# A change to a kernel

A Trainium2 kernel in raw Bass. Each change is traced through the code before it is run; then its result is given, and at the end why.

## The inputs

From the reference program:

~~~python
D_MODEL = 1024
BATCH = 1
SEQ = 512
DEPTH = 2
DEC_BATCH = 1
DEC_SEQ = 32
PAST_LEN = 128
CHUNK = 64
HEAD_DIM = 64
A_HEADS = 4
A_PREV_CHUNKS = 8
A_BAND = A_PREV_CHUNKS * CHUNK
A_REL_CLIP = 128
B_HEADS = 8
B_NOPE = 64
B_ROPE = 32
B_V = 64
B_Q_RANK = 384
B_KV_RANK = 256
ROPE_THETA = 10000.0
MLA_SCALE = (B_NOPE + B_ROPE) ** -0.5
Q_BLOCK = 128
C_HEADS = 4
C_KV_HEADS = 2
C_GROUP = C_HEADS // C_KV_HEADS
C_WINDOW = 128
C_BAND = (C_WINDOW // CHUNK) * CHUNK
T5_BUCKETS = 32
T5_MAX_DIST = 128
A_WIDTH = A_HEADS * HEAD_DIM
B_WIDTH = B_HEADS * B_V
C_WIDTH = C_HEADS * HEAD_DIM
MIX_WIDTH = A_WIDTH + B_WIDTH + C_WIDTH
IN_SIZES = (A_WIDTH, A_WIDTH, A_WIDTH, B_Q_RANK, B_KV_RANK, B_ROPE, C_WIDTH, C_KV_HEADS * HEAD_DIM, C_KV_HEADS * HEAD_DIM)
IN_WIDTH = sum(IN_SIZES)
IN_OFFSETS = tuple(int(o) for o in np.cumsum(IN_SIZES)[:-1])
FFN_HIDDEN = 2816
FFN_RESIDUAL = 0.5
EPS = 1e-6
NEG = -1e30
F32 = jnp.float32
kernel_name = 'hybrid_streaming_encoder_step'
~~~

The reference program's inputs, by name, type and shape:

~~~text
x_prompt: float32 [1, 512, 1024]
x_sample: float32 [1, 32, 1024]
cache_a_k: float32 [2, 1, 128, 4, 64]
cache_a_v: float32 [2, 1, 128, 4, 64]
cache_b_ckv: float32 [2, 1, 128, 256]
cache_b_krope: float32 [2, 1, 128, 32]
cache_c_k: float32 [2, 1, 128, 2, 64]
cache_c_v: float32 [2, 1, 128, 2, 64]
ffn1_norm: float32 [2, 1024]
ffn1_w_gu: float32 [2, 1024, 5632]
ffn1_w_down: float32 [2, 2816, 1024]
mix_norm: float32 [2, 1024]
w_in: float32 [2, 1024, 1952]
a_rel_bias: float32 [2, 257, 4]
b_q_norm: float32 [2, 384]
b_kv_norm: float32 [2, 256]
b_w_uq: float32 [2, 384, 8, 96]
b_w_uk: float32 [2, 256, 8, 64]
b_w_uv: float32 [2, 256, 8, 64]
c_sinks: float32 [2, 4]
t5_bias: float32 [32, 4]
w_out: float32 [2, 1024, 1024]
ffn2_norm: float32 [2, 1024]
ffn2_w_gu: float32 [2, 1024, 5632]
ffn2_w_down: float32 [2, 2816, 1024]
final_norm: float32 [1024]
~~~

## The kernel

This version passes the check below. Parts that the changes do not touch are left out, as marked.

~~~python
import math
from contextlib import ExitStack
import numpy as np
import concourse.bass as bass
from concourse import mybir
DEPTH, D, F = 2, 1024, 2816
SEQ, SAMPLE, PAST = 512, 32, 128
T = SEQ + SAMPLE
TK = T + PAST
HALF = T // 2
KHALF = TK // 2
P = 128
KD = D // P
NH = F // P
CHUNK = 64
CONSTS = 3 * P + CHUNK
HD = 64
AH, BH, CH, CKV = 4, 8, 4, 2
NOPE, ROPE = 64, 32
RQ, RKV = 384, 256
KQ, KKV = RQ // P, RKV // P
CLIP = 128
EPS = 1e-6
NEG = -1e30
MLA_SCALE = (NOPE + ROPE) ** -0.5
QK_SCALE = HD ** -0.5
UP_CHUNKS = 2 * NH
DOWN_SPLIT = (8, 7, 7)
DOWN_CHUNKS = KD * len(DOWN_SPLIT)
WIN_CHUNKS = 16
OUT_CHUNKS = KD
UP1 = 0
DOWN1 = UP1 + UP_CHUNKS
WIN = DOWN1 + DOWN_CHUNKS
WOUT = WIN + WIN_CHUNKS
UP2 = WOUT + OUT_CHUNKS
DOWN2 = UP2 + UP_CHUNKS
CHUNKS = DOWN2 + DOWN_CHUNKS
J_UP1, J_DOWN1 = 0, UP_CHUNKS
J_WIN = J_DOWN1 + KD
J_OUT = J_WIN + WIN_CHUNKS
J_UP2 = J_OUT + KD
J_DOWN2 = J_UP2 + UP_CHUNKS
JOBS = J_DOWN2 + KD
RAW, SPLIT, PAIRS, LEAD = 2, 4, 4, 3
STREAM = DEPTH * CHUNKS + LEAD
assert (STREAM - 1) % RAW == 0 and CHUNKS % SPLIT == 0 and JOBS % PAIRS == 0 and UP_CHUNKS % 4 == 0
W_CQ, W_CKV, W_KR, W_AV, W_CV, W_AK, W_AQ, W_CQC, W_CK = 0, 3, 5, 6, 8, 9, 11, 13, 15
G_MIX, G_FFN2, G_NEXT, G_Q, G_KV, GAINS = 0, KD, 2 * KD, 3 * KD, 3 * KD + KQ, 3 * KD + KQ + KKV
A_W, C_W = 4 * P, 2 * P + 1
S_W = SAMPLE + PAST
BIAS_A, BIAS_C = 0, AH * A_W
BIAS_SA = BIAS_C + CH * C_W
BIAS_SC = BIAS_SA + S_W
BIAS_W = BIAS_SC + S_W + 1
UQ_TILES = BH
M_UQ, M_UV, M_UK = 0, KQ * UQ_TILES * P, KQ * UQ_TILES * P + KKV * BH * HD
MLA_W = M_UK + KKV * 4 * P
QT = SEQ // P
ITEMS_AC = [(t, g, h) for t in range(QT) for g in "AC" for h in range(4)] + [(QT, g, 0) for g in "AC"]
ITEMS_B = [(t, "B", h) for t in range(QT) for h in range(BH)] + [(QT, "B", h) for h in (0, 4)]
ITEMS = ITEMS_AC + ITEMS_B
NI = len(ITEMS)
FIRST_B = len(ITEMS_AC)
GROUPS = 2 * (QT + 1)
S_RING, T_RING, P_RING = 3, 2, 3
TR_LAG, PV_LAG = 3, 4
LAGS = PV_LAG
assert S_RING == TR_LAG and (NI - 1) % S_RING < 2
def item_group(n):
    t, g, _ = ITEMS[n]
    return t + (QT + 1) * (g == "B")
def group_end(n):
    return item_group(n) if n + 1 == NI or item_group(n + 1) != item_group(n) else None
def place_in_group(n):
    return n - min(m for m in range(NI) if item_group(m) == item_group(n))
def by_vector(n):
    return n % 2 == 0 or ITEMS[n][0] == QT
def copies(n, vector):
    return sum(1 for i in range(n + 1) if by_vector(i) == vector)
WIN_FIRST = 8
WIN_PREPS = [("kv_sum", 0), ("q_sum", 0), ("key_rope", 0)] + [("value_rows", i) for i in range(QT + 1)]
WIN_SLOTS = [("job", c) for c in range(WIN_FIRST)]
for _i, _prep in enumerate(WIN_PREPS):
    WIN_SLOTS += [("job", WIN_FIRST + _i), _prep]
PREPS = len(WIN_SLOTS) - WIN_CHUNKS
assert len(WIN_SLOTS) % PAIRS == 0 and PREPS == QT + 4
def preps_until(slot):
    return sum(1 for kind, _ in WIN_SLOTS[:slot + 1] if kind != "job")
EXTRA_B = ([("uq", h, half) for h in range(BH) for half in range(2)] + [("uv", i, 0) for i in range(QT + 2)]
           + [("uk", k, half) for k in range(BH // 2) for half in range(2)])
EXTRA_OUT = [("out", m, half) for m in range(KD) for half in range(2)]
EXTRA = EXTRA_B + EXTRA_OUT
FIRST_OUT = len(EXTRA_B)
PER_CHUNK = 4
AT_END = 4
EXTRA_AT = (list(range(1, 1 + FIRST_OUT)) + list(range(FIRST_B + PV_LAG + 1, FIRST_B + PV_LAG + 1 + len(EXTRA_OUT) - AT_END))
            + list(range(NI, NI + AT_END)))
EXTRA_OF = {n: e for e, n in enumerate(EXTRA_AT)}
assert len(EXTRA_AT) == len(EXTRA)
def ends_chunk(e):
    return e >= FIRST_OUT and (e - FIRST_OUT) % PER_CHUNK == PER_CHUNK - 1
def extras_signalled(e):
    return sum(1 for i in range(e + 1) if not ends_chunk(i))
def extra_by_vector(e):
    return EXTRA[e][0] in ("uq", "out")
def extras_read(e, vector):
    return sum(1 for i in range(e + 1) if extra_by_vector(i) == vector)
def key_range(n):
    t, g, _ = ITEMS[n]
    first = max(0, t - 1) if g == "C" else 0
    return first * P, (t + 1 - first) * P
def score_width(n):
    t, g, _ = ITEMS[n]
    return (S_W if t == QT else key_range(n)[1]) + (g == "C")
def key_tiles(n):
    return 2 if ITEMS[n][0] == QT else key_range(n)[1] // P
def encoder_program(nc, x_in, w_stream, w_mla, gains_in, first_gain, tables_in, bias_in, consts_in,
                    ckv_cache_t, kr_cache_t, ak_cache_t, ck_cache_t, v_cache, rolls, outs):
    f32, f32r = mybir.dt.float32, mybir.dt.float32r
    ALU, ACT, AX = mybir.AluOpType, mybir.ActivationFunctionType, mybir.AxisListType.X
    y_out, ak_out, av_out, ckv_out, kr_out, ck_out, cv_out = outs
    with ExitStack() as ctx:
        def sb(name, shape, dt=f32, stack=ctx):
            return stack.enter_context(nc.sbuf_tensor(name, shape, dt))
        def sem(name):
            return ctx.enter_context(nc.semaphore(name))
# ... lines 128 to 145 left out
            xg_hi = sb("xg_hi", [P, KD, T], f32r, a)
            xg_lo = sb("xg_lo", [P, KD, T], f32r, a)
# ... lines 148 to 158 left out
                kb = sb("kb", [P, BH, TK], f32, e)
# ... lines 160 to 163 left out
            kr = sb("kr", [P, TK], f32, a)
# ... lines 165 to 177 left out
        sb("place_of_h", [P, max(2 * NH * T, 4 * T + 3 * TK + (QT + 2) * 3 * P + BIAS_W + max(KQ * T + M_UK, BH * TK)
                                 + MLA_W - M_UK + T + (KKV + 1) * TK + P_RING * 2 * 512 + (QT + 2) * BH * HD)])
        def qb(h, columns):
            part, tile = divmod(h, BH // 2)
            return q_place[:, part, KD // 2 + tile, columns]
        banks = ctx.enter_context(nc.psum_tensor("banks", [P, 8, 512], f32))
        def pair(j, width=HALF):
            q = j % PAIRS
            return banks[:, 2 * q:2 * q + 2, 0:width]
        def halves(ap):
            return ap.rearrange("p (a b) -> p a b", a=2)
        S_BANKS, T_BANKS, O_BANK, X_BANKS = (0, 1, 2), (4, 5), 6, (3, 7)
        def extra_bank(e):
            return X_BANKS[e % 2]
# ... lines 192 to 198 left out
        xg_hi_set, xg_set = sem("xg_hi_set"), sem("xg_set")
# ... lines 200 to 211 left out
        keys_set = sem("keys_set")
# ... lines 213 to 218 left out
        extra_done = sem("extra_done")
# ... lines 220 to 226 left out
        copied_act, copied_dve = sem("copied_act"), sem("copied_dve")
        head_done = sem("head_done")
        o_hi_set, o_set = sem("o_hi_set"), sem("o_set")
        y_gained, y_stored = sem("y_gained"), sem("y_stored")
        y_set = [sem(f"y_set{m}") for m in range(KD)]
        LATE_Y = (5, 6, 7)
        NORMS = 3
        SPLIT_AFTER_HI = {1: 0, 3: 1}
        EARLY = 5
        TABLES = 7 * 16
        PL = {output_done: KD // 2, lo_split: CHUNKS, hi_split: CHUNKS, chunk_used: CHUNKS, result_read: JOBS, xg_hi_set: 3 * KD,
# ... lines 238 to 247 left out
        INIT = {lo_split: RAW, chunk_used: SPLIT, result_read: PAIRS, xg_hi_set: KD, xg_set: KD,
                sq_one: EARLY - 1, sq_sum: EARLY + 1}
        def nth(s, l, k):
            return l * PL[s] + (k + INIT.get(s, 0))
        def alone(eng):
            eng.wait_ge(const_loaded, 16)
# ... lines 254 to 271 left out
        def _(act):
            def split_hi(l, c, i=0):
                w = chunk_width(c)
                act.wait_ge(raw_loaded[c % RAW], l * (16 * CHUNKS // RAW) + (i * (4 // RAW * 16) + (c // RAW + 1) * 16))
                act.wait_ge(chunk_used, nth(chunk_used, l, i * 4 + (c + 1 - SPLIT)))
                nc.scalar.activation(w_hi[c % SPLIT][:, 0:w], raw[c % RAW][:, 0:w], ACT.Copy).then_inc(hi_split, 1)
            def root(l, k):
                act.wait_ge(norm_summed, nth(norm_summed, l, k + 1))
                nc.scalar.activation(halves(rstd[:, :]), pair(3), ACT.Sqrt, bias=epsb[:, 0:1], scale=1.0 / D).then_inc(rms_set, 1)
            def gained_hi(l, m, job, column):
                act.wait_ge(result_read, nth(result_read, l, job + m + 1))
                nc.scalar.activation(xg_hi[:, m, :], x[:, m, :], ACT.Copy, scale=column).then_inc(xg_hi_set, 1)
            def up_steps(l, which, c0, i):
                for s in range(4):
                    split_hi(l, c0 + s + LEAD, i)
                    if s % 2 == 0:
                        job = (J_UP2 if which else J_UP1) + s
                        act.wait_ge(result_read, nth(result_read, l, i * 4 + (job + 1)))
                        nc.scalar.activation(gate[:, :], gate[:, :], ACT.Silu).then_inc(gate_silu, 1)
            def up_last(l, which, c0):
                for s in range(UP_CHUNKS - 4, UP_CHUNKS):
                    split_hi(l, c0 + s + LEAD)
                    if s % 2 == 0:
                        act.wait_ge(result_read, nth(result_read, l, (J_UP2 if which else J_UP1) + s + 1))
                        nc.scalar.activation(gate[:, :], gate[:, :], ACT.Silu).then_inc(gate_silu, 1)
            def ffn(l, which):
                c_up, c_down = (UP2, DOWN2) if which else (UP1, DOWN1)
                root(l, N_UP2 if which else N_UP1)
                with act.Fori(0, NH // 2 - 1) as i:
                    up_steps(l, which, c_up, i)
                up_last(l, which, c_up)
                if not which:
                    act.wait_ge(gains_loaded, nth(gains_loaded, l, 16))
                for c in range(DOWN_CHUNKS):
                    split_hi(l, c_down + c + LEAD)
                    if c % 3 == 2:
                        m = c // 3
                        g = (G_NEXT if which else G_MIX) + m
                        gained_hi(l, m, J_DOWN2 if which else J_DOWN1, gains[:, g:g + 1])
            def prep_result(l, slot):
                kind, k = WIN_SLOTS[slot]
                act.wait_ge(prep_done, nth(prep_done, l, preps_until(slot)))
                rows = SAMPLE if k == QT else P
                if kind == "kv_sum":
                    nc.scalar.activation(halves(gate[:, :]), pair(slot), ACT.Sqrt, bias=epsb[:, 0:1], scale=1.0 / RKV).then_inc(prep_act, 1)
                elif kind == "q_sum":
                    nc.scalar.activation(halves(up[:, :]), pair(slot), ACT.Sqrt, bias=epsb[:, 0:1], scale=1.0 / RQ).then_inc(prep_act, 1)
                elif kind == "key_rope":
                    nc.scalar.activation(halves(kr[:, 0:T]), pair(slot), ACT.Copy).then_inc(prep_act, 1)
                else:
                    nc.scalar.activation(vac[0:rows, k, :], banks[0:rows, 2 * (slot % PAIRS), 0:3 * P], ACT.Copy).then_inc(prep_act, 1)
            def extra_result(l, e):
                kind, k, half = EXTRA[e]
                if EXTRA[e] == ("uv", 0, 0):
                    act.wait_ge(values_stored, nth(values_stored, l, 32))
                act.wait_ge(extra_done, nth(extra_done, l, e + 1))
                rows = SAMPLE if k == QT else P
                if kind == "uv":
                    nc.scalar.activation(vb[0:rows, k, :], banks[0:rows, extra_bank(e), :], ACT.Copy).then_inc(extra_act, 1)
                else:
                    for i in range(2):
                        done = nc.scalar.activation(kb[0:NOPE, 2 * k + i, half * KHALF:(half + 1) * KHALF],
                                                    banks[NOPE * i:NOPE * (i + 1), extra_bank(e), 0:KHALF], ACT.Copy)
                    done.then_inc(extra_act, 1)
            def items(l):
                for n in range(NI + LAGS):
                    m = n - TR_LAG
                    if 0 <= m < NI and not by_vector(m):
                        act.wait_ge(transposed, nth(transposed, l, m + 1))
                        if m >= P_RING:
                            act.wait_ge(head_done, nth(head_done, l, m - P_RING + 1))
                        k = key_tiles(m)
                        nc.scalar.activation(pts[m % P_RING][:, 0:k, :],
                                             banks[:, T_BANKS[m % T_RING], 0:k * P].rearrange("p (a b) -> p a b", b=P),
                                             ACT.Copy).then_inc(copied_act, 1)
                    if n < NI:
                        w = score_width(n)
                        act.wait_ge(max_set, nth(max_set, l, n + 1))
                        if n >= P_RING:
                            act.wait_ge(transposed, nth(transposed, l, n - P_RING + 1))
                        nc.scalar.activation(probs[n % P_RING][:, 0:w], banks[:, S_BANKS[n % S_RING], 0:w], ACT.Exp,
                                             bias=nmx[:, n:n + 1], accum_out=rs[:, n:n + 1]).then_inc(probs_set, 1)
                    h = n - (FIRST_B - BH)
                    if 0 <= h < BH:
                        if h == 0:
                            act.wait_ge(extra_done, nth(extra_done, l, EXTRA.index(("uk", 0, 0))))
                        nc.scalar.activation(kb[NOPE:P, h, :], kr[NOPE:P, :], ACT.Copy).then_inc(keys_set, 1)
                    if n in EXTRA_OF:
                        e = EXTRA_OF[n]
                        if not extra_by_vector(e):
                            extra_result(l, e)
                        elif ends_chunk(e):
                            split_hi(l, WOUT + SPLIT + (e - FIRST_OUT) // PER_CHUNK)
                    m = n - PV_LAG
                    if 0 <= m < NI and group_end(m) is not None:
                        g = group_end(m)
                        act.wait_ge(head_done, nth(head_done, l, m + 1))
                        part, bank = output_places(g, xg_hi, banks[:, O_BANK, :])
                        nc.scalar.activation(part, bank, ACT.Copy).then_inc(o_hi_set, 1)
            act.dma_start(gain0[:, :], first_gain).then_inc(gain_loaded, 16)
            for k in range(0, KD, 2):
                act.dma_start(x[:, k, :], x_in[:, k, :]).then_inc(x_loaded[k], 16)
            act.dma_start(consts[:, :], consts_in).then_inc(const_loaded, 16)
            split_hi(0, 0)
            act.wait_ge(gain_loaded, 16)
            for m in range(KD):
                act.wait_ge(x_loaded[m], 16)
                nc.scalar.activation(xg_hi[:, m, :], x[:, m, :], ACT.Copy, scale=gain0[:, m:m + 1]).then_inc(xg_hi_set, 1)
                if m == KD - 3:
                    split_hi(0, 1)
            split_hi(0, 2)
            for dst, old in rolls:
                act.dma_start(dst, old).then_inc(rolled, 16)
            act.wait_ge(const_loaded, 16)
            act.wait_ge(eps_set, 1)
            with act.Fori(0, DEPTH) as l:
# ... lines 388 to 394 left out
                act.dma_start(ckv[:, :, T:TK], ckv_cache_t[l]).then_inc(tables_loaded, 16)
                act.dma_start(kr[:, T:TK], kr_cache_t[l]).then_inc(tables_loaded, 16)
                act.dma_start(ak[:, :, T:TK], ak_cache_t[l]).then_inc(tables_loaded, 16)
                act.dma_start(ck[:, T:TK], ck_cache_t[l]).then_inc(tables_loaded, 16)
# ... lines 399 to 401 left out
                for slot, (kind, c) in enumerate(WIN_SLOTS):
                    if kind != "job":
                        prep_result(l, slot)
                        if kind == "key_rope":
                            act.wait_ge(prep_act, nth(prep_act, l, preps_until(slot)))
                            act.dma_start(kr_out[l], kr[0:ROPE, 0:T]).then_inc(stores, 16)
                        continue
                    split_hi(l, WIN + c + LEAD)
                    if W_CQ < c <= W_CQ + KQ:
                        m = c - 1 - W_CQ
                        act.wait_ge(zsq_sum, nth(zsq_sum, l, m + 1))
                        nc.scalar.activation(zq[:, m, :], zq[:, m, :], ACT.Copy, scale=gains[:, G_Q + m:G_Q + m + 1]).then_inc(zq_gained, 1)
                    if c == W_AQ:
                        act.wait_ge(result_read, nth(result_read, l, J_WIN + c))
# ... lines 416 to 436 left out
            for m in LATE_Y:
                nc.scalar.activation(x[:, m, :], x[:, m, :], ACT.Copy, scale=gains[:, G_NEXT + m:G_NEXT + m + 1]).then_inc(y_gained, 1)
            act.wait_ge(norm_summed, DEPTH * NORMS + 1)
            nc.scalar.activation(halves(rstd[:, :]), pair(0), ACT.Sqrt, bias=epsb[:, 0:1], scale=1.0 / D).then_inc(rms_set, 1)
# ... lines 441 to 448 left out
            def square_and_add(tile, acc, one, total, first):
                if first:
                    nc.gpsimd.tensor_tensor(acc, tile, tile, ALU.mult).then_inc(total[0], 1)
                    return
                pool.wait_ge(*total)
                nc.gpsimd.tensor_tensor(sq[:, :], tile, tile, ALU.mult).then_inc(one[0], 1)
                pool.wait_ge(*one)
                nc.gpsimd.tensor_tensor(acc, acc, sq[:, :], ALU.add).then_inc(total[0], 1)
# ... lines 457 to 463 left out
                def norm(k, job):
                    pool.wait_ge(norm_summed, nth(norm_summed, l, k + 1))
                    for m in range(KD):
                        pool.wait_ge(result_read, nth(result_read, l, job + m + 1))
                        square_and_add(x[:, m, :], sqacc[:, :], (sq_one, nth(sq_one, l, k * (KD - 1) + m)),
                                       (sq_sum, nth(sq_sum, l, k * KD + m)), m == 0)
# ... lines 470 to 490 left out
        def _(dve):
            def split_lo(l, c, i=0):
                w = chunk_width(c)
                dve.wait_ge(hi_split, nth(hi_split, l, i * 4 + (c + 1)))
                nc.vector.scalar_tensor_tensor(w_lo[c % SPLIT][:, 0:w], raw[c % RAW][:, 0:w], 1.0,
                                               w_hi[c % SPLIT][:, 0:w].bitcast(f32), ALU.mult, ALU.subtract).then_inc(lo_split, 1)
            def gained_lo(m, column):
                nc.vector.scalar_tensor_tensor(xg_lo[:, m, :], x[:, m, :], column, xg_hi[:, m, :].bitcast(f32),
                                               ALU.mult, ALU.subtract).then_inc(xg_set, 1)
            def reciprocal_root(l, k):
                dve.wait_ge(rms_set, nth(rms_set, l, k + 1))
                nc.vector.reciprocal(rstd[:, :], rstd[:, :]).then_inc(rstd_set, 1)
                alone(dve)
                dve.wait_ge(rstd_set, nth(rstd_set, l, k + 1))
# ... lines 505 to 517 left out
            def up_as(tile):
                return up[:, :] if len(tile.shape) == 2 else up[:, :].unsqueeze(1)
            def ffn(l, which):
                c_up, c_down = (UP2, DOWN2) if which else (UP1, DOWN1)
                j_down = J_DOWN2 if which else J_DOWN1
                reciprocal_root(l, N_UP2 if which else N_UP1)
                with dve.Fori(0, NH // 2 - 1) as i:
                    for s in range(4):
                        split_lo(l, c_up + s + LEAD, i)
                        dve.wait_ge(chunk_used, nth(chunk_used, l, i * 4 + (c_up + s + 1)))
                        tile = bass.ds(i * 2 + s // 2, 1)
                        hidden_step(l, which, s, i, h_hi[:, tile, :], h_lo[:, tile, :])
                for s in range(UP_CHUNKS - 4, UP_CHUNKS):
                    split_lo(l, c_up + s + LEAD)
                    dve.wait_ge(chunk_used, nth(chunk_used, l, c_up + s + 1))
                    hidden_step(l, which, s, 0, h_hi[:, s // 2, :], h_lo[:, s // 2, :])
                for c in range(DOWN_CHUNKS):
                    split_lo(l, c_down + c + LEAD)
                    if c % 3 == 2:
                        m = c // 3
                        dve.wait_ge(chunk_used, nth(chunk_used, l, c_down + c + 1))
                        nc.vector.scalar_tensor_tensor(halves(x[:, m, :]), pair(m), 0.5, halves(x[:, m, :]), ALU.mult, ALU.add).then_inc(result_read, 1)
                        dve.wait_ge(result_read, nth(result_read, l, j_down + m + 1))
                        dve.wait_ge(xg_hi_set, nth(xg_hi_set, l, (N_UP2 if which else N_UP1) * KD + m + 1))
                        g = (G_NEXT if which else G_MIX) + m
                        gained_lo(m, gains[:, g:g + 1])
            def output_gained_lo(l, m):
                dve.wait_ge(result_read, nth(result_read, l, J_OUT + m + 1))
                dve.wait_ge(xg_hi_set, nth(xg_hi_set, l, N_WIN * KD + m + 1))
                gained_lo(m, gains[:, G_FFN2 + m:G_FFN2 + m + 1])
            def extra_result(l, e):
                kind, k, half = EXTRA[e]
                columns = slice(half * HALF, (half + 1) * HALF)
                if ends_chunk(e):
                    dve.wait_ge(chunk_used, nth(chunk_used, l, WOUT + (e - FIRST_OUT) // PER_CHUNK + 1))
                else:
                    dve.wait_ge(extra_done, nth(extra_done, l, extras_signalled(e)))
                if kind == "uq":
                    nc.vector.tensor_tensor(qb(k, columns), banks[:, extra_bank(e), 0:HALF], tab[:, columns], ALU.mult).then_inc(extra_dve, 1)
                else:
                    nc.vector.scalar_tensor_tensor(x[:, k, columns], banks[:, extra_bank(e), 0:HALF], 1.0, x[:, k, columns],
                                                   ALU.mult, ALU.add).then_inc(extra_dve, 1)
            def items(l):
                for n in range(NI + LAGS):
                    if n < NI:
                        t, g, h = ITEMS[n]
                        w = score_width(n)
                        scores = banks[:, S_BANKS[n % S_RING], 0:w]
                        dve.wait_ge(scored, nth(scored, l, n + 1))
                        if g == "A":
                            b = BIAS_SA if t == QT else BIAS_A + h * A_W + A_W - w
                            nc.vector.tensor_tensor(scores, scores, bias[:, b:b + w], ALU.add).then_inc(biased, 1)
                            dve.wait_ge(biased, nth(biased, l, 1 + sum(1 for i in range(n) if ITEMS[i][1] == "A")))
                        nc.vector.tensor_reduce(nmx[:, n:n + 1], scores, AX, ALU.max, negate=True).then_inc(max_set, 1)
                    m = n - 1
                    if 0 <= m < NI:
                        dve.wait_ge(probs_set, nth(probs_set, l, m + 1))
                        nc.vector.reciprocal(rinv[:, m:m + 1], rs[:, m:m + 1]).then_inc(sum_inv, 1)
                    m = n - TR_LAG
                    if 0 <= m < NI and by_vector(m):
                        dve.wait_ge(transposed, nth(transposed, l, m + 1))
                        if m >= P_RING:
                            dve.wait_ge(head_done, nth(head_done, l, m - P_RING + 1))
                        bank = banks[:, T_BANKS[m % T_RING], :]
                        if ITEMS[m][0] == QT:
                            nc.vector.tensor_copy(pts[m % P_RING][0:SAMPLE, 0, :], bank[0:SAMPLE, 0:P])
                            nc.vector.tensor_copy(pts[m % P_RING][:, 1, :], bank[:, P:2 * P]).then_inc(copied_dve, 1)
                        else:
                            k = key_tiles(m)
                            nc.vector.tensor_copy(pts[m % P_RING][:, 0:k, :], bank[:, 0:k * P].rearrange("p (a b) -> p a b", b=P)).then_inc(copied_dve, 1)
                    if n in EXTRA_OF and extra_by_vector(EXTRA_OF[n]):
                        e = EXTRA_OF[n]
                        extra_result(l, e)
                        if ends_chunk(e):
                            split_lo(l, WOUT + SPLIT + (e - FIRST_OUT) // PER_CHUNK)
                    m = n - PV_LAG
                    if 0 <= m < NI and group_end(m) is not None:
                        g = group_end(m)
                        dve.wait_ge(o_hi_set, nth(o_hi_set, l, g + 1))
                        part, bank = output_places(g, xg_lo, banks[:, O_BANK, :])
                        hi_part, _ = output_places(g, xg_hi, banks[:, O_BANK, :])
                        nc.vector.tensor_tensor(part, bank, hi_part.bitcast(f32), ALU.subtract).then_inc(o_set, 1)
            nc.vector.memset(epsb[:, :], EPS).then_inc(eps_set, 1)
            dve.sem_inc(lo_split, RAW)
            dve.sem_inc(result_read, PAIRS)
            split_lo(0, 0)
            for m in range(KD):
                dve.wait_ge(xg_hi_set, m + 1)
                gained_lo(m, gain0[:, m:m + 1])
                if m == KD - 2:
                    split_lo(0, 1)
            for m in range(EARLY, KD):
                place = gate if m == EARLY else up
                if m > EARLY + 1:
                    dve.wait_ge(late_sq, 2 * (m - EARLY) - 1)
                nc.vector.tensor_tensor(place[:, :], x[:, m, :], x[:, m, :], ALU.mult).then_inc(late_sq, 1)
                if m > EARLY:
                    dve.wait_ge(late_sq, 2 * (m - EARLY))
                    nc.vector.tensor_tensor(gate[:, :], gate[:, :], up[:, :], ALU.add).then_inc(late_sq, 1)
            split_lo(0, 2)
            with dve.Fori(0, DEPTH) as l:
                ffn(l, 0)
                reciprocal_root(l, N_WIN)
                for slot, (kind, c) in enumerate(WIN_SLOTS):
# ... lines 622 to 628 left out
                    if kind == "key_rope":
                        dve.wait_ge(prep_act, nth(prep_act, l, preps_until(WIN_SLOTS.index(("q_sum", 0)))))
                        nc.vector.reciprocal(up[:, :], up[:, :]).then_inc(latent_rstd, 1)
                        dve.wait_ge(latent_rstd, nth(latent_rstd, l, 2))
# ... lines 633 to 638 left out
                    dve.wait_ge(chunk_used, nth(chunk_used, l, WIN + c + 1))
                    if c in range(W_AQ, W_AQ + 2) or c in range(W_CQC, W_CQC + 2):
                        place = aq[:, c - W_AQ, :] if c < W_CQC else cq[:, c - W_CQC, :]
                        nc.vector.scalar_tensor_tensor(halves(place), pair(slot), QK_SCALE, halves(rstd[:, :]), ALU.mult, ALU.mult).then_inc(result_read, 1)
                        continue
                    place = (zq[:, c - W_CQ, :] if c < W_CKV else ckv[:, c - W_CKV, 0:T] if c < W_KR else kr[:, 0:T] if c < W_AV
                             else vt[:, c - W_AV, :] if c < W_AK else ak[:, c - W_AK, 0:T] if c < W_AQ else ck[:, 0:T])
                    nc.vector.tensor_tensor(halves(place), pair(slot), halves(rstd[:, :]), ALU.mult).then_inc(result_read, 1)
                    if c == W_KR:
                        dve.wait_ge(tables_loaded, nth(tables_loaded, l, TABLES))
                        dve.wait_ge(result_read, nth(result_read, l, J_WIN + c + 1))
                        nc.vector.scalar_tensor_tensor(kr[:, 0:T], kr[:, 0:T], 1.0, tab[:, :], ALU.mult, ALU.mult).then_inc(rope_part, 1)
                split_lo(l, WOUT + LEAD)
                items(l)
# ... lines 653 to 673 left out
        def _(pe):
            mm = nc.tensor.matmul
            def tile_products(job, slot, k, hi, lo, first, last, which=(0, 1)):
                wk = slice(k * P, (k + 1) * P)
                steps = [(w_hi, hi), (w_hi, lo), (w_lo, hi)]
                for n, (w, v) in enumerate(steps):
                    for half in which:
                        done = mm(banks[:, 2 * (job % PAIRS) + half, 0:HALF], w[slot][:, wk], v[:, half * HALF:(half + 1) * HALF],
                                  start=first and n == 0, stop=last and n == 2)
                return done
            def job8(l, c, j, i=0, first_norm=None, slot=None):
                pe.wait_ge(lo_split, nth(lo_split, l, i * 4 + (c + 1)))
                if slot is None:
                    slot = j
                    pe.wait_ge(result_read, nth(result_read, l, i * 4 + (j + 1 - PAIRS)))
                for k in range(KD):
                    if first_norm is not None:
                        pe.wait_ge(xg_set, nth(xg_set, l, first_norm * KD + k + 1 - KD))
                    done = tile_products(slot, c % SPLIT, k, xg_hi[:, k, :], xg_lo[:, k, :], k == 0, k == KD - 1)
                done.then_inc(chunk_used, 1)
            def sum_of(acc, job):
                for half in range(2):
                    done = mm(banks[:, 2 * (job % PAIRS) + half, 0:HALF], ones, acc[:, half * HALF:(half + 1) * HALF], start=True, stop=True)
                return done
# ... lines 698 to 711 left out
            def ffn(l, which):
                c_up, c_down, j_up, j_down = (UP2, DOWN2, J_UP2, J_DOWN2) if which else (UP1, DOWN1, J_UP1, J_DOWN1)
                first_jobs(l, c_up, j_up, N_UP2 if which else N_UP1)
                with pe.Fori(1, NH // 2) as i:
                    for s in range(4):
                        job8(l, c_up + s, j_up + s, i)
                with pe.Fori(0, KD // 4) as i:
                    for s in range(4 * len(DOWN_SPLIT)):
                        m, part = divmod(s, len(DOWN_SPLIT))
                        if part == 0:
                            pe.wait_ge(result_read, nth(result_read, l, i * 4 + (j_down + m + 1 - PAIRS)))
                        k0 = sum(DOWN_SPLIT[:part])
                        k1 = k0 + DOWN_SPLIT[part]
                        pe.wait_ge(lo_split, nth(lo_split, l, i * (4 * len(DOWN_SPLIT)) + (c_down + s + 1)))
                        if m == 0:
                            pe.wait_ge(h_set, nth(h_set, l, which * NH + k1))
                        for k in range(k0, k1):
                            done = tile_products(m, s % SPLIT, k - k0, h_hi[:, k, :], h_lo[:, k, :], k == 0, k == NH - 1)
                        done.then_inc(chunk_used, 1)
            def free_pair(l, slot):
                kind, c = WIN_SLOTS[slot - PAIRS]
                if kind == "job":
                    pe.wait_ge(result_read, nth(result_read, l, J_WIN + c + 1))
                else:
                    pe.wait_ge(prep_act, nth(prep_act, l, preps_until(slot - PAIRS)))
            def prep_unit(l, slot):
                kind, k = WIN_SLOTS[slot]
                bank = 2 * (slot % PAIRS)
                if kind == "kv_sum":
                    pe.wait_ge(zsq_sum, nth(zsq_sum, l, KQ + KKV))
# ... lines 742 to 744 left out
                elif kind == "key_rope":
                    pe.wait_ge(rope_part, nth(rope_part, l, 1))
                    for half in range(2):
                        done = mm(banks[:, bank + half, 0:HALF], sel[NOPE:P, :], kr[NOPE:P, half * HALF:(half + 1) * HALF], start=True, stop=True)
                else:
                    if k == 0:
                        pe.wait_ge(result_read, nth(result_read, l, J_WIN + W_CV + 1))
                    rows = SAMPLE if k == QT else P
                    for m in range(3):
                        done = nc.tensor.transpose(banks[0:rows, bank, m * P:(m + 1) * P], vt[:, m, k * P:k * P + rows], ident)
                done.then_inc(prep_done, 1)
            def extra_product(l, e):
                kind, k, half = EXTRA[e]
                bank = extra_bank(e)
                before = e - 2
                if before >= 0:
# ... lines 761 to 764 left out
                if kind == "uq":
                    for c in range(KQ):
                        at = M_UQ + (c * UQ_TILES + k) * P
                        done = mm(banks[:, bank, 0:HALF], mla_quv[:, at:at + P], zq[:, c, half * HALF:(half + 1) * HALF],
                                  start=c == 0, stop=c == KQ - 1)
                elif kind == "uv":
                    rows = SAMPLE if k == QT else P
                    at = k * P if k <= QT else T
                    for c in range(KKV):
                        w = M_UV + c * BH * HD
                        done = mm(banks[0:rows, bank, :], ckv[:, c, at:at + rows], mla_quv[:, w:w + BH * HD], start=c == 0, stop=c == KKV - 1)
                elif kind == "uk":
                    for c in range(KKV):
                        at = (c * 4 + k) * P
                        done = mm(banks[:, bank, 0:KHALF], mla_k[:, at:at + P], ckv[:, c, half * KHALF:(half + 1) * KHALF],
                                  start=c == 0, stop=c == KKV - 1)
                else:
                    o = e - FIRST_OUT
                    c = WOUT + o // PER_CHUNK
                    if o == 0:
                        pe.wait_ge(o_set, nth(o_set, l, QT + 1))
                    if o % PER_CHUNK == 0:
                        pe.wait_ge(lo_split, nth(lo_split, l, c + 1))
                    columns = slice(half * HALF, (half + 1) * HALF)
                    for f in range(KD // 2):
                        wk = slice(((k % 2) * (KD // 2) + f) * P, ((k % 2) * (KD // 2) + f + 1) * P)
                        for step, (w, v) in enumerate(((w_hi, xg_hi), (w_hi, xg_lo), (w_lo, xg_hi))):
                            done = mm(banks[:, bank, 0:HALF], w[c % SPLIT][:, wk], v[:, f, columns],
                                      start=f == 0 and step == 0, stop=f == KD // 2 - 1 and step == 2)
                done.then_inc(chunk_used if ends_chunk(e) else extra_done, 1)
            def output_job(l, m):
                c = WOUT + OUT_CHUNKS // 2 + m // 2
                if m % 2 == 0:
                    pe.wait_ge(lo_split, nth(lo_split, l, c + 1))
                if m >= PAIRS:
                    pe.wait_ge(result_read, nth(result_read, l, J_OUT + m + 1 - PAIRS))
                for f in range(KD // 2):
                    k = KD // 2 + f
                    if m == 0:
                        tile_products(m, c % SPLIT, f, xg_hi[:, k, :], xg_lo[:, k, :], f == 0, f == KD // 2 - 1, (0,))
                if m == 0:
                    pe.wait_ge(o_set, nth(o_set, l, GROUPS))
                for f in range(KD // 2):
                    k = KD // 2 + f
                    done = tile_products(m, c % SPLIT, (m % 2) * (KD // 2) + f, xg_hi[:, k, :], xg_lo[:, k, :], f == 0, f == KD // 2 - 1,
                                         (1,) if m == 0 else (0, 1))
                    if m == KD - 1 and f < KD // 2 - 1:
                        done.then_inc(input_free, 1)
                done.then_inc(chunk_used if m % 2 == 1 else output_done, 1)
            def scores(l, n):
                t, g, h = ITEMS[n]
                bank = S_BANKS[n % S_RING]
                if t < QT:
                    first, w = key_range(n)
                    q, keys, out = slice(t * P, (t + 1) * P), slice(first, first + w), banks[:, bank, 0:w]
                    if g == "A":
                        r = slice(HD * (h % 2), HD * (h % 2) + HD)
                        done = mm(out, aq[r, h // 2, q], ak[r, h // 2, keys], start=True, stop=True)
                    elif g == "B":
                        mm(out, qb(h, q), kb[:, h, keys], start=True, stop=True)
                        done = mm(banks[:, bank, w - CHUNK:w], ident, mask, start=False, stop=True, skip_group_check=True)
                    else:
                        j, i = divmod(h, CH // CKV)
                        r = slice(HD * j, HD * j + HD)
                        b = BIAS_C + h * C_W + C_W - 1 - w
                        mm(banks[:, bank, 0:w + 1], ident, bias[:, b:b + w + 1], start=True, stop=True)
                        done = mm(out, cq[r, i, q], ck[r, keys], start=False, stop=True, skip_group_check=True)
                else:
                    q, keys = slice(SEQ, T), slice(SEQ, TK)
                    if g == "C":
                        mm(banks[:, bank, 0:S_W + 1], ident, bias[:, BIAS_SC:BIAS_SC + S_W + 1], start=True, stop=True)
                    for i in range(4):
                        out = banks[SAMPLE * i:SAMPLE * (i + 1), bank, 0:S_W]
                        if g == "A":
                            r = slice(HD * (i % 2), HD * (i % 2) + HD)
                            done = mm(out, aq[r, i // 2, q], ak[r, i // 2, keys], start=True, stop=True)
                        elif g == "B":
                            done = mm(out, qb(h + i, q), kb[:, h + i, keys], start=True, stop=True)
                        else:
                            j, k = divmod(i, CH // CKV)
                            r = slice(HD * j, HD * j + HD)
                            done = mm(out, cq[r, k, q], ck[r, keys], start=False, stop=True, skip_group_check=True)
                done.then_inc(scored, 1)
            def transpose_probs(l, n):
# ... lines 849 to 852 left out
                pe.wait_ge(normed, nth(normed, l, n + 1))
                bank, p = T_BANKS[n % T_RING], probs[n % P_RING]
                if ITEMS[n][0] == QT:
                    nc.tensor.transpose(banks[0:SAMPLE, bank, 0:P], p[:, 0:SAMPLE], ident)
                    done = nc.tensor.transpose(banks[:, bank, P:2 * P], p[:, SAMPLE:S_W], ident)
                else:
                    for k in range(key_tiles(n)):
                        done = nc.tensor.transpose(banks[:, bank, k * P:(k + 1) * P], p[:, k * P:(k + 1) * P], ident)
                done.then_inc(transposed, 1)
            def value_tile(g, h, row, rows):
                if g == "B":
                    return vb[0:rows, row, HD * h:HD * h + HD]
                at = HD * h if g == "A" else AH * HD + HD * (h // (CH // CKV))
                return vac[0:rows, row, at:at + HD]
            def times_values(l, n):
                t, kind, h = ITEMS[n]
                g = item_group(n)
                copied = copied_dve if by_vector(n) else copied_act
                pe.wait_ge(copied, nth(copied, l, copies(n, by_vector(n))))
                if g >= 1:
                    pe.wait_ge(o_set, nth(o_set, l, g))
                bank = O_BANK
                i0 = place_in_group(n)
                def place(i, columns):
                    return banks[HD * (i % 2):HD * (i % 2) + HD, bank, P * (i // 2):P * (i // 2) + columns]
                if t < QT:
                    tiles = key_tiles(n)
                    for k in range(tiles):
                        row = key_range(n)[0] // P + k
                        done = mm(place(i0, P), value_tile(kind, h, row, P), pts[n % P_RING][:, k, :], start=k == 0, stop=k == tiles - 1)
                else:
                    for i in range(4):
                        q = slice(SAMPLE * i, SAMPLE * (i + 1))
                        out = place(4 * i0 + i, SAMPLE)
                        mm(out, value_tile(kind, h + i, QT + 1, P), pts[n % P_RING][:, 1, q], start=True, stop=False)
                        done = mm(out, value_tile(kind, h + i, QT, SAMPLE), pts[n % P_RING][0:SAMPLE, 0, q], start=False, stop=True)
                done.then_inc(head_done, 1)
            def items(l):
                for n in range(NI + LAGS):
                    if n == FIRST_B:
                        pe.wait_ge(keys_set, nth(keys_set, l, BH))
                        pe.wait_ge(extra_act, nth(extra_act, l, PL[extra_act]))
                    if 0 <= n - TR_LAG < NI:
                        transpose_probs(l, n - TR_LAG)
                    if n < NI:
                        scores(l, n)
                    if n in EXTRA_OF:
                        extra_product(l, EXTRA_OF[n])
                    if 0 <= n - PV_LAG < NI:
                        times_values(l, n - PV_LAG)
            pe.sem_inc(chunk_used, SPLIT)
            with pe.Fori(0, DEPTH) as l:
                ffn(l, 0)
                first_jobs(l, WIN, J_WIN, N_WIN)
                for slot in range(PAIRS, len(WIN_SLOTS)):
                    kind, c = WIN_SLOTS[slot]
                    free_pair(l, slot)
                    if kind == "job":
                        job8(l, WIN + c, J_WIN + c, slot=slot)
                    else:
                        prep_unit(l, slot)
                pe.wait_ge(result_read, nth(result_read, l, J_OUT))
                pe.wait_ge(prep_act, nth(prep_act, l, PREPS))
                pe.wait_ge(zq_gained, nth(zq_gained, l, KQ))
                pe.wait_ge(latent_set, nth(latent_set, l, KKV))
                pe.wait_ge(tables_loaded, nth(tables_loaded, l, TABLES))
                pe.wait_ge(mla_loaded, nth(mla_loaded, l, 32))
                items(l)
                alone(pe)
                pe.wait_ge(extra_dve, nth(extra_dve, l, PL[extra_dve]))
                pe.wait_ge(o_set, nth(o_set, l, GROUPS - 2))
                for m in range(KD):
                    output_job(l, m)
                ffn(l, 1)
            pe.wait_ge(sq_sum, DEPTH * NORMS * KD + INIT[sq_sum])
            pe.wait_ge(result_read, DEPTH * JOBS + PAIRS)
            sum_of(sqacc, 0).then_inc(norm_summed, 1)
def chunk_width(c):
    c %= CHUNKS
    for start in (DOWN1, DOWN2):
        if start <= c < start + DOWN_CHUNKS:
            return DOWN_SPLIT[(c - start) % len(DOWN_SPLIT)] * P
    return 8 * P
def output_places(g, part, bank):
    f = 4 * (g // (QT + 1))
    t = g % (QT + 1)
    rows = P if t < QT else SAMPLE
    return part[:, f:f + 4, t * P:t * P + rows], bank.rearrange("p (a b) -> p a b", b=P)[:, :, 0:rows]
def t5_bucket(rel):
    half, exact = 16, 8
    n = np.abs(rel)
    large = exact + (np.log(np.maximum(n, 1).astype(np.float32) / np.float32(exact)) / np.float32(math.log(P / exact))
                     * np.float32(half - exact)).astype(np.int32)
    return np.where(rel > 0, half, 0) + np.where(n < exact, n, np.minimum(large, half - 1))
def kernel(**inputs):
    import concourse.bacc as bacc
    from concourse.bass_utils import run_bass_kernel_spmd
    a = {k: np.asarray(v) for k, v in inputs.items()}
    def stream():
        stream = np.zeros((STREAM, P, 8 * P), np.float32)
        out = stream[:DEPTH * CHUNKS].reshape(DEPTH, CHUNKS, P, 8 * P)
        def eight(w):
            return w.reshape(KD, P, -1, P).transpose(2, 1, 0, 3).reshape(-1, P, 8 * P)
        for l in range(DEPTH):
            for up0, down0, gu, down in ((UP1, DOWN1, "ffn1_w_gu", "ffn1_w_down"), (UP2, DOWN2, "ffn2_w_gu", "ffn2_w_down")):
                w = eight(a[gu][l])
                out[l, up0:up0 + UP_CHUNKS:2] = w[:NH]
                out[l, up0 + 1:up0 + UP_CHUNKS:2] = w[NH:]
                d = a[down][l].reshape(NH, P, KD, P).transpose(2, 1, 0, 3)
                for part, n in enumerate(DOWN_SPLIT):
                    k = sum(DOWN_SPLIT[:part])
                    out[l, down0 + part:down0 + DOWN_CHUNKS:len(DOWN_SPLIT), :, :n * P] = d[:, :, k:k + n].reshape(KD, P, n * P)
            w = a["w_in"][l]
            at = np.cumsum([0, 256, 256, 256, RQ, RKV, ROPE, 256, 128, 128])
            k_rope = w[:, at[5]:at[6]]
            swapped = np.concatenate([k_rope[:, ROPE // 2:], k_rope[:, :ROPE // 2]], 1)
            c_q = w[:, at[6]:at[7]].reshape(D, CKV, CH // CKV, HD).transpose(0, 2, 1, 3).reshape(D, -1)
            cols = [w[:, at[3]:at[4]], w[:, at[4]:at[5]], k_rope, swapped, k_rope, swapped, w[:, at[2]:at[3]], w[:, at[8]:at[9]],
                    w[:, at[1]:at[2]], w[:, at[0]:at[1]], c_q, w[:, at[7]:at[8]]]
            out[l, WIN:WIN + WIN_CHUNKS] = eight(np.concatenate(cols, 1))
            w = a["w_out"][l]
            b0, c0 = AH * HD, (AH + BH) * HD
            for start, rows in ((WOUT, np.concatenate([w[:b0], w[c0:]], 0)), (WOUT + OUT_CHUNKS // 2, w[b0:c0])):
                tiles = rows.reshape(KD // 2, P, KD // 2, 2, P).transpose(2, 1, 3, 0, 4)
                out[l, start:start + OUT_CHUNKS // 2] = tiles.reshape(OUT_CHUNKS // 2, P, 8 * P)
        return stream
    def latent_weights():
        uq = a["b_w_uq"]
        rope = uq[..., NOPE:]
        per_head = np.concatenate([uq, rope[..., ROPE // 2:], rope[..., :ROPE // 2]], -1)
        parts = [per_head.reshape(DEPTH, KQ, P, UQ_TILES * P),
                 a["b_w_uv"].reshape(DEPTH, KKV, P, BH * HD), a["b_w_uk"].reshape(DEPTH, KKV, P, 4 * P)]
        return np.concatenate([p.transpose(0, 2, 1, 3).reshape(DEPTH, P, -1) for p in parts], -1)
    def feature_tiles(v):
        return np.swapaxes(v.reshape(*v.shape[:-1], -1, P), -1, -2)
    def gains():
        follows = np.concatenate([a["ffn1_norm"][1:], a["final_norm"][None]], 0)
        return np.concatenate([feature_tiles(v) for v in (a["mix_norm"], a["ffn2_norm"], follows, a["b_q_norm"], a["b_kv_norm"])], -1)
    def rope_tables():
        half = ROPE // 2
        freqs = np.float32(10000.0) ** (-np.arange(half, dtype=np.float32) / np.float32(half))
        pos = np.concatenate([np.arange(SEQ), PAST + np.arange(SAMPLE)]).astype(np.float32)
        ang = freqs[:, None] * pos[None, :]
        cos, sin = np.cos(ang).astype(np.float32), np.sin(ang).astype(np.float32)
        c, s = np.concatenate([cos, cos]), np.concatenate([-sin, sin])
        return np.concatenate([np.ones((NOPE, T), np.float32), c, s])
    def bias_tables():
        out = np.zeros((DEPTH, P, BIAS_W), np.float32)
# ... lines 1001 to 1005 left out
        masked_c = (chunk_c > q // CHUNK) | (chunk_c < q // CHUNK - 2)
        sq = np.arange(SAMPLE)[:, None]
        s_key = np.concatenate([np.arange(SAMPLE), np.arange(PAST) - PAST])[None, :]
        for l in range(DEPTH):
# ... lines 1010 to 1026 left out
    def cached_columns(c, tiles):
        return c.reshape(DEPTH, PAST, tiles, P).transpose(0, 3, 2, 1)
    arrays = {
# ... lines 1030 to 1033 left out
        "kr_cache_t": np.tile(a["cache_b_krope"][:, 0].transpose(0, 2, 1), (1, P // ROPE, 1)),
# ... lines 1035 to 1041 left out
    for name, v in (arrays | old).items():
        fed[name] = np.ascontiguousarray(v, dtype=np.float32)
        aps[name] = nc.dram_tensor(name, fed[name].shape, mybir.dt.float32, kind="ExternalInput").ap()
    def output(name, shape):
        return nc.dram_tensor(name, shape, mybir.dt.float32, kind="ExternalOutput").ap()
# ... lines 1047 to 1052 left out
    r = run_bass_kernel_spmd(nc, [fed], core_ids=[0]).results[0]
    def rows(name):
        v = np.asarray(r[name])
        if v.ndim == 3 and name != "y_out":
            return np.swapaxes(v, -1, -2)
        v = np.moveaxis(v, -1, -3)
        return np.swapaxes(v, -1, -2).reshape(*v.shape[:-2], -1)
    y, ak, av, ckv, kr, ck, cv = (rows(n) for n in ("y_out", "ak_out", "av_out", "ckv_out", "kr_out", "ck_out", "cv_out"))
    def heads(v):
        return v.reshape(*v.shape[:-1], -1, HD)[:, None]
    def rolled(name, new):
        return heads(np.concatenate([np.asarray(r["rolled_" + name]), new[:, SEQ:]], 1))
# ... lines 1065 to 1069 left out
~~~

## The check

Each version is built for the chip and then run in the instruction-level simulator with its race detector on. The run must end, and the outputs must be finite and agree with the reference within bounds. A version can fail by a data race, a semaphore race, a deadlock, NaN or inf, wrong values, a read of memory that it has not written, or a refusal by the build. The simulator fills memory that was never written with NaN and refuses most reads of bytes that still belong to an earlier tile.

## Change 1, to the kernel above

~~~diff
--- before.py
+++ after.py
@@ -62,14 +62,14 @@
 ITEMS = ITEMS_AC + ITEMS_B
 NI = len(ITEMS)
 FIRST_B = len(ITEMS_AC)
-GROUPS = 2 * (QT + 1)
+GROUPS = 4 * (QT + 1)
 S_RING, T_RING, P_RING = 3, 2, 3
 TR_LAG, PV_LAG = 3, 4
 LAGS = PV_LAG
 assert S_RING == TR_LAG and (NI - 1) % S_RING < 2
 def item_group(n):
-    t, g, _ = ITEMS[n]
-    return t + (QT + 1) * (g == "B")
+    t, g, h = ITEMS[n]
+    return 2 * t + (g == "C" or h >= 4) + GROUPS // 2 * (g == "B")
 def group_end(n):
     return item_group(n) if n + 1 == NI or item_group(n + 1) != item_group(n) else None
 def place_in_group(n):
@@ -366,7 +366,7 @@
                     if 0 <= m < NI and group_end(m) is not None:
                         g = group_end(m)
                         act.wait_ge(head_done, nth(head_done, l, m + 1))
-                        part, bank = output_places(g, xg_hi, banks[:, O_BANK, :])
+                        part, bank = output_places(g, xg_hi, banks[:, O_BANK, :], g % 2)
                         nc.scalar.activation(part, bank, ACT.Copy).then_inc(o_hi_set, 1)
             act.dma_start(gain0[:, :], first_gain).then_inc(gain_loaded, 16)
             for k in range(0, KD, 2):
@@ -594,8 +594,8 @@
                     if 0 <= m < NI and group_end(m) is not None:
                         g = group_end(m)
                         dve.wait_ge(o_hi_set, nth(o_hi_set, l, g + 1))
-                        part, bank = output_places(g, xg_lo, banks[:, O_BANK, :])
-                        hi_part, _ = output_places(g, xg_hi, banks[:, O_BANK, :])
+                        part, bank = output_places(g, xg_lo, banks[:, O_BANK, :], g % 2)
+                        hi_part, _ = output_places(g, xg_hi, banks[:, O_BANK, :], g % 2)
                         nc.vector.tensor_tensor(part, bank, hi_part.bitcast(f32), ALU.subtract).then_inc(o_set, 1)
             nc.vector.memset(epsb[:, :], EPS).then_inc(eps_set, 1)
             dve.sem_inc(lo_split, RAW)
@@ -782,7 +782,7 @@
                     o = e - FIRST_OUT
                     c = WOUT + o // PER_CHUNK
                     if o == 0:
-                        pe.wait_ge(o_set, nth(o_set, l, QT + 1))
+                        pe.wait_ge(o_set, nth(o_set, l, GROUPS // 2))
                     if o % PER_CHUNK == 0:
                         pe.wait_ge(lo_split, nth(lo_split, l, c + 1))
                     columns = slice(half * HALF, (half + 1) * HALF)
@@ -869,12 +869,12 @@
                 g = item_group(n)
                 copied = copied_dve if by_vector(n) else copied_act
                 pe.wait_ge(copied, nth(copied, l, copies(n, by_vector(n))))
-                if g >= 1:
-                    pe.wait_ge(o_set, nth(o_set, l, g))
-                bank = O_BANK
+                if g >= 2:
+                    pe.wait_ge(o_set, nth(o_set, l, g - 1))
                 i0 = place_in_group(n)
                 def place(i, columns):
-                    return banks[HD * (i % 2):HD * (i % 2) + HD, bank, P * (i // 2):P * (i // 2) + columns]
+                    at = P * (2 * (g % 2) + i // 2)
+                    return banks[HD * (i % 2):HD * (i % 2) + HD, O_BANK, at:at + columns]
                 if t < QT:
                     tiles = key_tiles(n)
                     for k in range(tiles):
@@ -883,7 +883,7 @@
                 else:
                     for i in range(4):
                         q = slice(SAMPLE * i, SAMPLE * (i + 1))
-                        out = place(4 * i0 + i, SAMPLE)
+                        out = place(i, SAMPLE)
                         mm(out, value_tile(kind, h + i, QT + 1, P), pts[n % P_RING][:, 1, q], start=True, stop=False)
                         done = mm(out, value_tile(kind, h + i, QT, SAMPLE), pts[n % P_RING][0:SAMPLE, 0, q], start=False, stop=True)
                 done.then_inc(head_done, 1)
@@ -920,7 +920,7 @@
                 items(l)
                 alone(pe)
                 pe.wait_ge(extra_dve, nth(extra_dve, l, PL[extra_dve]))
-                pe.wait_ge(o_set, nth(o_set, l, GROUPS - 2))
+                pe.wait_ge(o_set, nth(o_set, l, GROUPS - 4))
                 for m in range(KD):
                     output_job(l, m)
                 ffn(l, 1)
@@ -933,11 +933,11 @@
         if start <= c < start + DOWN_CHUNKS:
             return DOWN_SPLIT[(c - start) % len(DOWN_SPLIT)] * P
     return 8 * P
-def output_places(g, part, bank):
-    f = 4 * (g // (QT + 1))
-    t = g % (QT + 1)
+def output_places(g, part, bank, half):
+    t = g % (GROUPS // 2) // 2
+    f = 4 * (g // (GROUPS // 2)) + 2 * (g % 2)
     rows = P if t < QT else SAMPLE
-    return part[:, f:f + 4, t * P:t * P + rows], bank.rearrange("p (a b) -> p a b", b=P)[:, :, 0:rows]
+    return part[:, f:f + 2, t * P:t * P + rows], bank.rearrange("p (a b) -> p a b", b=P)[:, 2 * half:2 * half + 2, 0:rows]
 def t5_bucket(rel):
     half, exact = 16, 8
     n = np.abs(rel)
~~~

### Trace

1. The hunks in order.
- `GROUPS` goes from 10 to 20; `item_group` splits each old group into two. This touches `group_end`, `place_in_group` and the counts of `o_hi_set` and `o_set`.
- ACT `items`: `output_places` takes `g % 2`; it reads `O_BANK` (bank 6) and writes `xg_hi`.
- DVE `items`: the same argument; it reads bank 6 and `xg_hi` and writes `xg_lo`.
- `extra_product`: the `o_set` target `QT + 1` becomes `GROUPS // 2`.
- `times_values`: the guard becomes `g >= 2`, the target `g - 1`; `place` uses the column half `g % 2` of bank 6.
- Sample items: `place(4 * i0 + i)` becomes `place(i)`.
- Before `output_job`: the target `GROUPS - 2` becomes `GROUPS - 4`.
- `output_places`: new `t` and `f`, two tiles instead of four, a half of the bank.

2. Group numbering, with QT = 4, FIRST_B = 34, NI = 68. Items 0–3 (t=0, A) give g=0; items 4–7 (C) g=1; items 8–11 g=2; items 28–31 g=7; item 32 (4,A,0) g=8; item 33 (4,C,0) g=9. Items 34–37 (B, h 0–3) give g=10; items 38–41 g=11; item 66 (h=0) g=18; item 67 (h=4) g=19. Are there 20 contiguous groups, one increment each of `o_hi_set` and `o_set`? Yes: 20 per layer, equal to `GROUPS`. The `PL` entries for these two semaphores are left out, so their value cannot be read.

3. Data placement. `i0` runs 0..3 in every prompt group. For g=0, `at` is 0, 0, 128, 128; for g=1 it is 256, 256, 384, 384, on partitions 0–63 or 64–127 by `i % 2`. The old code put C heads at i0 = 4..7, columns 256–511, so the columns are unchanged. For item 33, old `place(4 + i)` gave columns 256 and 384; new `place(i)` with g=9 gives `P * (2 + i // 2)`, again 256 and 384. The highest column is 384 + 128 = 512, inside the bank.

4. `output_places`. g=1: t = 1 // 2 = 0, f = 0 + 2 = 2, bank tiles 2:4 into `xg_hi[:, 2:4, 0:128]`. g=9: t=4, f=2, rows 32, columns 512–543. g=10: t=0, f=4, tiles 0:2. g=19: t=4, f=6. Both operands have shape [128, 2, rows], and the tiles read are those the group's four heads wrote. The DVE instruction keeps one PSUM input. The values land where they did before.

5. Renumbered targets. `GROUPS // 2` = 10 means groups 0–9, all of A and C, are evacuated, as old 5 did. `GROUPS - 4` = 16 means groups through 15 (B, t=2, columns to 383), as old 8 did; the first half of `output_job` 0 reads columns 0–271. `nth(o_set, l, GROUPS)` inside `output_job` follows the constant to 20. All three keep their meaning.

6. Reuse of one half. Group g writes the same columns as group g−2. `pe.wait_ge(o_set, nth(o_set, l, g - 1))` passes when g−1 increments have arrived, that is groups 0..g−2. For g=2 the target is 1, set by the DVE subtract of group 0, which itself follows `dve.wait_ge(o_hi_set, ... g + 1)`. By address the overwrite is ordered after both readers. For g=0 and 1 of layer 1, PE has passed `o_set` at `GROUPS` in the previous layer's `output_job`. That suspicion closes.

7. The other half of the same bank. Is PE's write of group g ordered against the reads of group g−1? Take the first case, l=0, g=1.
- PE step n=7: `times_values(l, 3)` ends group 0 and raises `head_done` to 4.
- ACT step n=7, m=3: `act.wait_ge(head_done, nth(head_done, l, m + 1))` at 4, then the Copy reads bank 6, columns 0–255, all 128 partitions, and raises `o_hi_set` to 1.
- DVE step n=7: waits for `o_hi_set` at 1, then reads the same columns and raises `o_set` to 1.
- PE step n=8: `times_values(l, 4)`, g=1. `if g >= 2` is false, so there is no `o_set` wait. It writes bank 6, partitions 0–63, columns 256–383.

8. Does another PE wait give the order indirectly? `times_values(l, 4)` waits on `copied_dve` for item 4 (`by_vector(4)` holds); that copy is issued in DVE step n=7 (m = 7 − 3), ahead of the group-end block in the same step. `scores(l, 8)` has no wait. `transpose_probs(l, 5)` waits on `normed` for item 5, which descends from the Exp of item 5 in ACT step 5; its other waits are left out, as are the producer of `normed` and the `before` waits of `extra_product`. At n=8, `EXTRA_OF[8]` = 7 and `before` = 5, an extra issued at step 6. Every printed signal PE waits on in step 8 comes from instructions placed before the group-end reads of step 7. In the old code the same matmul belonged to the still open group, and the reads began only after all eight heads, with the next group held by `o_set` at g. That hold on the whole bank is what the change removes.

9. What the overlap means. The Trainium skill, page "PSUM — Partial Sum Buffer", states that two engines on one bank and quadrant at once raise `PSUM_COLLISION`, that different columns of the same bank and quadrant still collide, and that guarding must go by bank and quadrant rather than by address. Here PE writes quadrants 0–1 of bank 6 while ACT and then DVE read all four quadrants of it, with no semaphore between them. This is an unordered pair on one bank.

10. Middle and last trips. g=5 (item 20, PE step 24) waits for `o_set` at 4, groups 0–3, while group 4 is read from step 23. g=19 (item 67, step 71) waits for 18, groups through 17, while group 18 is read from step 70. Every boundary between groups repeats the pattern.

11. Remaining places. `start=True` of group g clears written-bits over bank 6, not data; group g−1 is finished accumulating, so its values stay readable. Every PE target on `o_set` is lower relative to the work than before or equal in meaning, so no cycle arises; `o_set` at 10 is asked at step 39 and produced at step 37. No space grows.

12. Weighing. Indices, shapes and values hold, and the printed counts agree. The missing order lies in the semaphore structure and is present on every schedule: the matmul of item 4 into bank 6 against the ACT Copy and DVE subtract of group 0. It is met at step 8 of the first layer's `items`, before any later count could matter. The forecast is a PSUM bank conflict reported as a data race; a pass would need the detector to judge by address only.

Verdict before the run: it fails with a data race (chance of passing: 9 in 100).

### Result

The version failed with a data race.

~~~text
PsumBankConflict: PSUM bank conflict (core 0): Activation READ(banks) and the earlier PE WRITE(banks) both use PSUM bank 6, partitions 0-31, and nothing orders them: the earlier instruction is PE instruction #4009 and engine Activation is only synchronized with PE instructions through #4003.
Prior Instruction I-6150 :  PE Matmult wait:S[copied_dve]>=R[PE_tmp_6147] out=[dt.float32@banks_set+3328:[[4096, 64], [1, 128]]] in=[dt.float32@pts1_set:[[512, 128], [1, 128]], dt.float32@vac_set+256:[[2304, 128], [1, 64]]] start_tensor_calc=True stop_tensor_calc=True tile_size=(128, 64) tile_position=(0, 0)  update:S[head_done]++1
Current Instruction I-702 : ACT Activation wait:S[head_done]>=R[Activation_tmp_671] out=[dt.float32r@xg_hi_set:[[4352, 128], [544, 2], [1, 128]]] in=[dt.float32@banks_set+3072:[[4096, 128], [1, 256]], 0, 1, 0] func=ActivationFunctionType.Copy  update:S[o_hi_set]++1
~~~

## Trying a fix

Step 9 found this fault: PE #4009 is item 4's matmul at banks+3328, bank 6 column 256; ACT's Copy at +3072 reads group 0, synchronized only through #4003. Alternate groups need separate banks; sending all extras to bank 3, with `before` at `e - 1`, frees bank 7.

~~~diff
--- before.py
+++ after.py
@@ -187,7 +187,7 @@
         def halves(ap):
             return ap.rearrange("p (a b) -> p a b", a=2)
-        S_BANKS, T_BANKS, O_BANK, X_BANKS = (0, 1, 2), (4, 5), 6, (3, 7)
+        S_BANKS, T_BANKS, O_BANK, X_BANKS = (0, 1, 2), (4, 5), 6, (3,)
         def extra_bank(e):
-            return X_BANKS[e % 2]
+            return X_BANKS[0]
         raw_loaded = [sem(f"raw_loaded{i}") for i in range(RAW)]
         hi_split, lo_split = sem("hi_split"), sem("lo_split")
@@ -367,5 +367,5 @@
                         g = group_end(m)
                         act.wait_ge(head_done, nth(head_done, l, m + 1))
-                        part, bank = output_places(g, xg_hi, banks[:, O_BANK, :], g % 2)
+                        part, bank = output_places(g, xg_hi, banks[:, O_BANK + g % 2, :], g % 2)
                         nc.scalar.activation(part, bank, ACT.Copy).then_inc(o_hi_set, 1)
             act.dma_start(gain0[:, :], first_gain).then_inc(gain_loaded, 16)
@@ -595,5 +595,5 @@
                         g = group_end(m)
                         dve.wait_ge(o_hi_set, nth(o_hi_set, l, g + 1))
-                        part, bank = output_places(g, xg_lo, banks[:, O_BANK, :], g % 2)
+                        part, bank = output_places(g, xg_lo, banks[:, O_BANK + g % 2, :], g % 2)
                         hi_part, _ = output_places(g, xg_hi, banks[:, O_BANK, :], g % 2)
                         nc.vector.tensor_tensor(part, bank, hi_part.bitcast(f32), ALU.subtract).then_inc(o_set, 1)
@@ -757,5 +757,5 @@
                 kind, k, half = EXTRA[e]
                 bank = extra_bank(e)
-                before = e - 2
+                before = e - 1
                 if before >= 0:
                     if extra_by_vector(before):
@@ -875,5 +875,5 @@
                 def place(i, columns):
                     at = P * (2 * (g % 2) + i // 2)
-                    return banks[HD * (i % 2):HD * (i % 2) + HD, O_BANK, at:at + columns]
+                    return banks[HD * (i % 2):HD * (i % 2) + HD, O_BANK + g % 2, at:at + columns]
                 if t < QT:
                     tiles = key_tiles(n)
~~~

Groups g and g−1 now use different banks, and `o_set` at g−1 covers both readers of g−2. Bank 3 needs every extra to wait for its predecessor; the left-out lines after `before` likely do that through `extras_read(before, ...)`. The predecessor is read one step earlier, so no cycle is expected. The left-out `PL` values of `o_set` and `o_hi_set` likely follow `GROUPS`. These hidden lines are the main risk; a pass is likely. Chance of passing: 86 in 100.

The patched version passed the check.

The pass confirms bank separation in the simulator; no chip ran it. The patch cures the fault and keeps the overlap between groups. It gives up alternating extras: each later extra waits for its predecessor's read. "The predecessor is read one step earlier" is not exact: extras 30 and 42 come 9 and 18 steps after their predecessors, whose reads are earlier still, so the conclusion stands. Waits after `before` and the `PL` values were guessed. Neither bank 3 nor bank 7 was tested alone; the column halves are now unneeded.

## Why change 1 failed

The rule is the one step 9 takes from the Trainium skill, page "PSUM — Partial Sum Buffer": order accesses by bank and quadrant. Before the change, heads A and C of a tile shared one group, and `o_set` at `g` held the next group until both readers finished. A chip would be harmed where the two overlap: that page reports `PSUM_COLLISION` and mostly wrong data for the reader.

The trace in hindsight. Steps 7 and 9 decided it and hold: the first named the unordered pair, the second supplied the bank rule.

Step 8 rested on left-out waits in `transpose_probs` and `extra_product` and on the unseen producer of `normed`. The message settles that none of them orders this pair, and it settles the doubt in step 12: the detector does not judge by address alone.

The `PL` entries left open in step 2 remain unseen, but the patched version's pass shows that its group counts work with them over both layers. The failing run stopped at group 0, so the DVE subtract and the later boundaries of step 10 were not reached there; the patched version ran them with neighbouring groups in different banks.

To carry over. When a change double-buffers inside one PSUM bank by columns and relaxes the producer's wait by one group, check whether TensorE's next write shares bank and quadrant with the ScalarE or VectorE read of the previous group. The same goes for any two of TensorE, ScalarE and VectorE in one bank and quadrant. Disjoint columns do not make such a pair safe unless semaphores order it, directly or through other instructions.
